# A change to a kernel

A Trainium2 kernel in raw Bass. Each change is traced through the code before it is run; then its result is given, and at the end why.

## The inputs

From the reference program:

~~~python
D_MODEL = 1024
BATCH = 1
SEQ = 512
DEPTH = 1
GLA_HEADS = 4
GLA_DK_HEAD = 64
GLA_DV_HEAD = 128
GLA_DK = GLA_HEADS * GLA_DK_HEAD
GLA_DV = GLA_HEADS * GLA_DV_HEAD
GLA_GATE_RANK = 16
GLA_GATE_TAU = 16.0
GLA_CHUNK = 64
SWA_Q_HEADS = 8
SWA_KV_HEADS = 2
SWA_HEAD_DIM = 64
SWA_WINDOW = 128
SWA_BLOCK = 128
SWA_Q_DIM = SWA_Q_HEADS * SWA_HEAD_DIM
SWA_KV_DIM = SWA_KV_HEADS * SWA_HEAD_DIM
POOL_GROUPS = 4
POOL_GROUP_DIM = 128
POOL_DIM = POOL_GROUPS * POOL_GROUP_DIM
POOL_WINDOWS = (2, 4, 8, 16)
N_BRANCHES = 3
D_FF = 2816
CONV_WIDTH = 3
RMS_EPS = 1e-6
SPLIT_SIZES = (GLA_DK, GLA_DK, GLA_DV, GLA_GATE_RANK, GLA_DV,
               SWA_Q_DIM, SWA_KV_DIM, SWA_KV_DIM,
               POOL_DIM,
               N_BRANCHES * D_MODEL)
N_IN = sum(SPLIT_SIZES)
SPLIT_POINTS = tuple(int(v) for v in np.cumsum(SPLIT_SIZES)[:-1])
DEPTH_2 = 2
CHUNK = 64
QBLOCK = 128
N_A = DEPTH_2 // 2
N_B = DEPTH_2 - N_A
FOX_HEADS = 16
FOX_HEAD_DIM = 64
MLA_HEADS = 16
CONV_W = 3
def setup_inputs(seed=0):
    out = dict(first_inputs(seed))
    for name, value in second_inputs(seed + 1).items():
        if name != "x":
            out[name + "_2"] = value
    return out
def setup_inputs(seed=0):
    import zlib
    import numpy as np
    out = dict(_drawn_inputs(seed))
    spreads = {}
    factors = {'gla_b_gate': 2.723,
     'swa_sinks': 6.131,
     'ffn_conv_b': 6.574,
     'fox_norm_2': 8.0,
     'kv_in_norm_2': 8.0,
     'kv_norm_2': 8.0,
     'mla_norm_2': 8.0,
     'q_norm_2': 8.0,
     'ffn_norm_2': 7.84,
     'ffn_conv_b_2': 8.0,
     'final_norm_2': 2.839}
    for name, (base, spread) in spreads.items():
        noise = np.random.default_rng([zlib.crc32(name.encode()), seed]).standard_normal(out[name].shape)
        drawn = base * np.exp(spread * noise) if base else spread * noise
        out[name] = __import__('jax').numpy.asarray(drawn.astype(out[name].dtype))
    for name, factor in factors.items():
        out[name] = (out[name] * factor).astype(out[name].dtype)
    return out
~~~

## The kernel

This version passes the check below. Parts that the changes do not touch are left out, as marked.

~~~python
from contextlib import ExitStack
import numpy as np
import concourse.bass as bass
from concourse import mybir
ALU = mybir.AluOpType
ACT = mybir.ActivationFunctionType
AX = mybir.AxisListType
F32 = mybir.dt.float32
F32R = mybir.dt.float32r
BF16 = mybir.dt.bfloat16
U8 = mybir.dt.uint8
P = 128
T = 512
NT = T // P
D = 1024
KD = D // P
# ... lines 17 to 35 left out
    first = [("g", POOL, 0), ("g", POOL, 1), ("y", POOL, 0), ("y", POOL, 1), ("g", POOL, 2), ("g", POOL, 3),
             ("y", POOL, 2), ("g", POOL, 4), ("g", POOL, 5), ("y", POOL, 3), ("y", POOL, 4), ("g", POOL, 6),
             ("y", POOL, 5), ("y", POOL, 6), ("g", POOL, 7), ("g", SWA, 0), ("y", POOL, 7),
             ("g", SWA, 1), ("g", SWA, 2), ("g", SWA, 3), ("g", SWA, 4)]
# ... lines 40 to 51 left out
ROWS = ((1, 384, 128), (2, 0, 256), (1, 0, 384), (0, 0, 512))
# ... lines 53 to 56 left out
COLS = ((0, 0, 512), (1, 0, 384), (2, 0, 256), (1, 384, 128))
# ... lines 58 to 65 left out
        col, out = 0, []
        for group, matrix, first, blocks in parts:
# ... lines 68 to 71 left out
    def whole(group, blocks=KD):
        for first in range(0, blocks, BLOCKS):
# ... lines 74 to 85 left out
    for first in range(0, KD, 2):
# ... lines 87 to 132 left out
    for first in range(0, MLA_H, BLOCKS):
# ... lines 134 to 139 left out
CHUNK_PARTS, PARTS, DONE, FREED = [], {}, {}, []
_n = 0
for _chunk in linear_plan():
    for _group, _, _first, _blocks, _col in _chunk:
# ... lines 144 to 153 left out
def bank_table():
    bank, prior, last, turn = {}, {}, {}, 0
# ... lines 156 to 164 left out
        bank[group], prior[group] = b, last.get(b, 0)
        last[b] = DRAIN[group]
    return bank, prior
BANK, PRIOR = bank_table()
# ... lines 169 to 182 left out
NCONST = _at
def on_chip_model(nc, xT, weights, params, consts, masks16, masks8, gate_up, pool_w, rope, resets, outT):
    with ExitStack() as ctx:
        def sem(name):
            return ctx.enter_context(nc.semaphore(name))
# ... lines 188 to 206 left out
        X = keep("X", [P, KD, T])
        PAR = keep("PAR", [P, NPARAM])
        CON = keep("CON", [P, NCONST])
        M16 = keep("M16", [P, 5 * P], BF16)
        poolw_at = keep.at
        POOLW = keep("POOLW", [P, 4, P])
        RSTD = keep("RSTD", [P, T])
        sumsq_at = keep.at
        SUMSQ = keep("SUMSQ", [P, T])
        sq_at = keep.at
        SQ = keep("SQ", [P, 2, T])
        WARM = keep("WARM", [P, 1])
        RCOL = keep("RCOL", [P, NT])
# ... lines 220 to 229 left out
        NMX = mix("NMX", [P, 8])
        DS = mix("DS", [P, 8])
        ES = mix("ES", [P, 8])
        SSUM = mix("SSUM", [P, 8])
# ... lines 234 to 281 left out
        FB = nc.alloc_sbuf_tensor_at("FB", [P, KD, T], F32, offset=hh_at)
# ... lines 283 to 346 left out
        assert max(r.at for r in (mix, tmp, ffn, fox, mla)) <= arena + ARENA
        ps = ctx.enter_context(nc.psum_tensor("ps", [P, 8, T], F32))
        EX = ps[:, 6:8, :].rearrange("p a t -> p (a t)")
        par_in, w_in, x_in = sem("par_in"), [sem(f"w_in{s}") for s in range(RING)], [sem(f"x_in{n}") for n in range(KD // 2)]
        low_lo, second_in = sem("low_lo"), sem("second_in")
        const_in, first_in, first_hi = sem("const_in"), sem("first_in"), sem("first_hi")
        w_hi, w_lo = sem("w_hi"), sem("w_lo")
        lin_done, drained = sem("lin_done"), sem("drained")
        h_hi, h_lo, sq_done, sumsq, cleared = sem("h_hi"), sem("h_lo"), sem("sq_done"), sem("sumsq"), sem("cleared")
        stat_done, ln_done, rstd_done, x_done = sem("stat_done"), sem("ln_done"), sem("rstd_done"), sem("x_done")
        col_done, col_read = sem("col_done"), sem("col_read")
        g_l, g_z, g_act, g_dve = sem("g_l"), sem("g_z"), sem("g_act"), sem("g_dve")
        g_ex, g_dec, g_lev, g_s, g_sel = sem("g_ex"), sem("g_dec"), sem("g_lev"), sem("g_s"), sem("g_sel")
        g_kd, g_kt, g_kdt, g_ds, g_st, g_qe = (sem(n) for n in ("g_kd", "g_kt", "g_kdt", "g_ds", "g_st", "g_qe"))
        g_o, g_sq, g_ss, g_ln, g_rg, g_silu, g_r, g_hi = (
            sem(n) for n in ("g_o", "g_sq", "g_ss", "g_ln", "g_rg", "g_silu", "g_r", "g_hi"))
        s_s, s_m, s_e, s_p, s_t, s_turned, s_o, s_hi, s_y, s_dve = (
            sem(n) for n in ("s_s", "s_m", "s_e", "s_p", "s_t", "s_turned", "s_o", "s_hi", "s_y", "s_dve"))
        s_vt, s_values = sem("s_vt"), sem("s_values")
        p_dve, p_d, p_o, p_hi, p_y = (sem(n) for n in ("p_dve", "p_d", "p_o", "p_hi", "p_y"))
        gated, mer_dve, merged, merged_tiles = (sem(n) for n in ("gated", "mer_dve", "merged", "merged_tiles"))
        tap, conv_done, act_done, ffn_dve, acts = (sem(n) for n in ("tap", "conv_done", "act_done", "ffn_dve", "acts"))
        post_dve = sem("post_dve")
        a_s, a_m, a_e, a_p, a_t, a_pt, a_o, a_hi, a_rs = (
            sem(n) for n in ("a_s", "a_m", "a_e", "a_p", "a_t", "a_pt", "a_o", "a_hi", "a_rs"))
        f_act, f_dve, f_qk, f_v, f_y = (sem(n) for n in ("f_act", "f_dve", "f_qk", "f_v", "f_y"))
        fq_hi, fk_hi, f_cum = (sem(n) for n in ("fq_hi", "fk_hi", "f_cum"))
        m_rot, m_dve, lat_hi, lat_done, m_y, cs_in = (
            sem(n) for n in ("m_rot", "m_dve", "lat_hi", "lat_done", "m_y", "cs_in"))
        q_hi, k_hi, kr_hi, rope_hi, head_ready = (sem(n) for n in ("q_hi", "k_hi", "kr_hi", "rope_hi", "head_ready"))
# ... lines 377 to 384 stand in the diff
                [("mixpre", 8, 8), ("mixpost", 8, 0), ("ffnpre0", 8, 8), ("ffnpost", 8, 0), ("fox", 8, 8),
                 ("ffnpre1", 8, 8), ("kvin", 8, 8), ("kvn", 2, 0), ("mla", 0, 8), ("qn", 6, 0), ("ffnpre2", 8, 8),
                 ("final", 8, 0)]):
            SQ_AT[site], HH_AT[site] = n_sq, n_hh
            n_sq, n_hh = n_sq + squares, n_hh + tiles
        for k, site in enumerate(["mixpre", "mixpost", "ffnpre0", "ffnpost", "fox", "ffnpre1", "kvin", "kvn", "qn",
# ... lines 391 to 396 stand in the diff
            return CON[:, CONST[name] + at:CONST[name] + at + n]
        ident, ones = con("ident", P), con("ones", P)
# ... lines 399 to 405 stand in the diff
            def __init__(self, eng, s, start=0):
                self.eng, self.s, self.n = eng, s, start
            def __call__(self, ins):
# ... lines 409 to 413 left out
        def _(sp):
# ... lines 415 to 419 left out
            for n in range(KD // 2):
                if n == 0:
                    sp.dma_start(X[:, 0, :], xT[:, 0, :]).then_inc(x_in[0], 16)
                    sp.dma_start(RAW[:, 0, 0:PIECE], weights[0, :, 0:PIECE]).then_inc(first_in, 16)
                    sp.dma_start(X[:, 1, :], xT[:, 1, :]).then_inc(second_in, 16)
                else:
                    sp.dma_start(X[:, 2 * n:2 * n + 2, :], xT[:, 2 * n:2 * n + 2, :]).then_inc(x_in[n], 16)
# ... lines 427 to 444 left out
            for n, half in enumerate(TOKEN_HALVES):
                for j in range(0, KD, 2):
                    sp.wait_ge(out_ready, n * KD + j + 2)
                    sp.dma_start(outT[:, j:j + 2, half], X[:, j:j + 2, half]).then_inc(out_done, 16)
# ... lines 449 to 452 left out
        def _(pool):
# ... lines 454 to 467 left out
        def _(pe):
# ... lines 469 to 481 left out
            def part(name, at, hi, lo, ready=None, tiles=None):
                c, first, blocks, col = PARTS[name][at]
                begin, end = tiles or (first, first + blocks)
# ... lines 485 to 497 left out
            def first_tile(names, hi, lo, site):
                for name in names:
                    c, _, _, col = PARTS[name][0]
# ... lines 501 to 506 left out
                for name in names:
                    c, _, _, col = PARTS[name][0]
                    pe.matmul(ps[:, BANK[name], :], WHI[:, c % RING, col:col + P], lo[0], start=False, stop=False
                              ).then_inc(lin_done, 1)
            def low_part(at, hi, lo, ready):
                c, first, blocks, col = PARTS["low"][at]
                for n in range(blocks):
# ... lines 514 to 516 left out
                    if k:
                        pe.matmul(ps[0:16, BANK["low"], :], WHI[:, c % RING, w:w + 16], lo[k], start=False, stop=False,
                                  skip_group_check=True)
                    mm = pe.matmul(ps[0:32, BANK["low"], :], WHI[:, c % RING, w:w + 32], hi[k], start=k == 0,
                                   stop=k == KD - 1, skip_group_check=True)
                    if k == 0:
                        pe.matmul(ps[0:16, BANK["low"], :], WHI[:, c % RING, w:w + 16], lo[k], start=False, stop=False,
                                  skip_group_check=True)
# ... lines 525 to 528 left out
            def token_part(name, at, width, hi, lo, last, rows, ready=None):
                c, first, blocks, col = PARTS[name][at]
# ... lines 531 to 533 left out
                for n, r in enumerate(rows):
                    o, q = ps[:, BANK[name], n * width:(n + 1) * width], slice(r * P, (r + 1) * P)
                    for m in range(blocks // per):
# ... lines 537 to 544 left out
            def first_token_tile(names, hi, lo, site):
                slot = PARTS[names[0]][0][0] % RING
                for r, name in enumerate(names):
# ... lines 548 to 551 left out
                    pe.matmul(ps[:, BANK[name], :], hi[0][:, q], WHI[:, slot, 0:T], start=True, stop=False)
                    pe.matmul(ps[:, BANK[name], :], hi[0][:, q], WLO[:, slot, 0:T], start=False, stop=False)
                pe.wait_ge(h_lo, HH_AT[site] + 1)
                for r, name in enumerate(names):
                    q = slice(r * P, (r + 1) * P)
                    pe.matmul(ps[:, BANK[name], :], lo[0][:, q], WHI[:, slot, 0:T], start=False, stop=False
                              ).then_inc(lin_done, 1)
# ... lines 559 to 572 stand in the diff
                return h_lo, HH_AT[site]
            M_, CQ_, L_ = (as_tiles(MH), as_tiles(ML)), (as_tiles(CQH), as_tiles(CQL)), (as_tiles(LH), as_tiles(LL))
            FO_, MO_ = (as_tiles(FOH), as_tiles(FOL)), (as_tiles(MOH), as_tiles(MOL))
            branches = [(as_tiles(a), as_tiles(b)) for a, b in ((YGH, YGL), (YSH, YSL), (YPH, YPL))]
            def by_token_scale(site):
                pe.wait_ge(rstd_done, STAT_AT[site] + 1)
                for n in range(NT):
                    mm = pe.matmul(ps[:, 7, n:n + 1], RSTD[0:1, n * P:(n + 1) * P], CON[0:1, CONST["ones"]:CONST["ones"] + 1],
                                   start=True, stop=True)
                mm.then_inc(col_done, 1)
            def gla_scores(level):
                if level:
                    pe.wait_ge(g_lev, level)
                for pair in range(2):
                    if level:
                        pe.wait_ge(g_sel, 4 * (level - 1) + 2 * pair + 2)
                    for n in range(pair * 2, pair * 2 + 2):
                        for a in range(2):
                            for v in range(2):
                                rows = slice(v * 64, v * 64 + 64)
                                if level:
                                    at = slice(a * T + n * P, a * T + (n + 1) * P)
                                    k_, q_ = KT[rows, at], QT[rows, at]
                                else:
                                    k_, q_ = FT[rows, F_K + a, n * P:(n + 1) * P], FT[rows, F_Q + a, n * P:(n + 1) * P]
# ... lines 598 to 600 left out
            def gla_turn_keys():
                pe.wait_ge(g_kd, 1)
                for n in range(NT):
                    pe.wait_ge(g_sel, NT * len(LEVELS) + n + 1)
                for n in range(NT):
# ... lines 606 to 609 left out
            def gla_states():
                pe.wait_ge(g_kdt, 2)
                for c in range(NCHUNK - 1):
                    rows, n = slice(c % 2 * 64, c % 2 * 64 + 64), c // 2
# ... lines 614 to 618 left out
            def gla_outputs():
                pe.wait_ge(g_st, 2 * (NCHUNK - 1))
                pe.wait_ge(g_qe, 1)
                for a in range(2):
                    for h in (2 * a, 2 * a + 1):
                        for n in range(NT):
                            pe.matmul(ps[:, 2 + h, n * P:(n + 1) * P], GV[:, n, h * P:(h + 1) * P],
                                      ATT[:, h % 2 * 2 + n // 2, n % 2 * 2 + a, :], start=n == 0, stop=False,
                                      skip_group_check=True)
                    for c in range(1, NCHUNK):
                        for h in (2 * a, 2 * a + 1):
                            rows = slice(h % 2 * 64, h % 2 * 64 + 64)
# ... lines 631 to 634 left out
            def gla_sum(h):
# ... lines 636 to 640 left out
                pe.matmul(ps[:, 6 + h % 2, :], ones, SQ[:, h % 2, :], start=True, stop=True).then_inc(g_ss, 1)
# ... lines 642 to 649 left out
            def swa_scores(n):
# ... lines 651 to 657 left out
                for h in (0, 4, 1, 5, 2, 6, 3, 7):
                    v, g = h // SWA_G, h % SWA_G
                    rows = slice(v * 64, v * 64 + 64)
                    keys = 2 if n else 1
                    mm = pe.matmul(ps[:, 2 + h // 2, h % 2 * 256 + (2 - keys) * P:h % 2 * 256 + 256],
                                   FT[rows, F_SQ + g, n * P:(n + 1) * P],
                                   FT[rows, F_SK, (n + 1 - keys) * P:(n + 1) * P], start=False, stop=True,
                                   skip_group_check=True)
# ... lines 666 to 798 left out
            part("wout.0", 0, *M_, (merged_tiles, 0), (0, 6))
            part("wout.1", 0, *M_, None, (0, 6))
            part("wout.0", 0, *M_, (merged_tiles, 0), (6, KD))
# ... lines 802 to 809 stand in the diff
                if f == 0:
                    first_tile(UP0_HEAD, *h, site)
                    for k in range(1, KD):
                        for n, name in enumerate(UP0_HEAD):
# ... lines 814 to 818 left out
                    if q == 0:
                        stats(site, 8)
                    group(f"val{f}.{q}", *h)
# ... lines 822 to 829 stand in the diff
                        bank, col, length = ROWS[i]
                        own = ps[:, B + bank, col + i * P:col + (i + 1) * P]
                        for m, (q_, k_) in enumerate(pairs):
                            pe.matmul(ps[:, B + bank, col:col + length], q_[:, i * P:(i + 1) * P], k_[:, 0:length],
                                      start=m == 0, stop=False)
                        mm = pe.matmul(own, M16[:, 0:P], M16[:, full * P:(full + 1) * P], start=False, stop=True)
                    mm.then_inc(a_s, 1)
            def turn(n, B, probs):
                pe.wait_ge(a_p, n + 1)
                for bank, tiles in ((0, (0,)), (1, (1, 3)), (2, (2,))):
                    for j in tiles:
                        _, col, _ = COLS[j]
                        for i in range(j, NT):
                            rb, rc, _ = ROWS[i]
                            at = rb * T + rc + j * P
                            mm = pe.transpose(ps[:, B + bank, col + (i - j) * P:col + (i - j + 1) * P],
                                              probs[:, at:at + P], ident)
                    mm.then_inc(a_t, 1)
            def weigh(n, out, turned, values):
                pe.wait_ge(a_pt, n * 3 + 3)
                for j in range(NT):
                    bank, col, length = COLS[j]
                    mm = pe.matmul(out[:, j * P:T], values(j), turned[:, bank * T + col:bank * T + col + length],
                                   start=j == 0, stop=j == NT - 1)
                mm.then_inc(a_o, 1)
            first_token_tile([f"fv0.{r}" for r in range(NT)], *H, "fox")
            part("foxf", 0, *H)
            for k in range(1, KD):
                for r in range(NT):
# ... lines 859 to 867 left out
            def fox_scores(p, h):
                B, r = 2 + 3 * h, p % 2
                for i in (3, 2, 0, 1):
                    bank, col, _ = ROWS[i]
                    pe.matmul(ps[:, B + bank, col + i * P:col + (i + 1) * P], M16[:, 0:P], M16[:, 2 * P:3 * P],
                              start=BANK_START[i], stop=False, skip_group_check=True)
                for tiles in BY_BANK:
                    for i in tiles:
                        bank, col, length = ROWS[i]
# ... lines 877 to 880 left out
            def fox_pair(p, r):
# ... lines 882 to 901 left out
                for j in range(NT):
                    bank, col, length = COLS[j]
                    for h in range(2):
                        half = slice(64 * h, 64 * h + 64)
# ... lines 906 to 936 left out
            def mla_scores(n):
# ... lines 938 to 940 left out
                for i in (3, 2, 0, 1):
                    bank, col, _ = ROWS[i]
# ... lines 943 to 947 left out
                for tiles in BY_BANK:
                    for i in tiles:
                        bank, col, length = ROWS[i]
                        products = ([(qh, kh), (ql, kh), (qh, kl)] if i else [(QNF[:, odd, :], KNP[:, odd, :])]) + turned
                        for m, (q_, k_) in enumerate(products):
                            mm = pe.matmul(ps[:, 2 + 3 * odd + bank, col:col + length], q_[:, i * P:(i + 1) * P],
                                           k_[:, 0:length], start=False, stop=m == len(products) - 1,
                                           skip_group_check=True)
# ... lines 956 to 1007 left out
            for j in range(2, KD):
                group(f"mlao.{j}", *MO_)
            ffn(2)
# ... lines 1011 to 1019 stand in the diff
                        w = slice((k - first) * P, (k - first + 1) * P)
                        weights_ready(c, w.stop)
                        mm = split_mm(ps[:, LAST_BANK[n], half], WHI[:, c % RING, w], WLO[:, c % RING, w],
# ... lines 1023 to 1033 stand in the diff
            def casts(last):
                for c in range(cast[0], min(last + 1, CHUNKS)):
                    slot, cols = c % RING, chunk_cols(c)
                    act.wait_ge(w_in[slot], 16 * (c // RING + 1))
                    act.activation(WHI[:, slot, 0:cols], RAW[:, slot, 0:cols], ACT.Copy).then_inc(w_hi, 1)
                cast[0] = max(cast[0], last + 1)
            def apart():
                act.sem_inc(waited, 1)
            def product(name):
                act.wait_ge(drained, DRAIN[name])
            def root(site, n, target):
                at = STAT_AT[site]
                act.wait_ge(stat_done, at + 1)
# ... lines 1047 to 1052 stand in the diff
                act.wait_ge(warm, warmed[0])
            def square(j, slot, source, site):
                act.wait_ge(sumsq, j + (SQ_AT[site] + 1))
                apart()
                act.activation(SQ[:, slot, :], source, ACT.Square).then_inc(sq_done, 1)
            def h_tile(j, slot, gain, site, squares=True):
                apart()
                act.activation(H_OF.get(site, H)[0][j], tile(X, j), ACT.Copy, scale=par(gain, j)).then_inc(h_hi, 1)
                if squares:
                    square(j, slot, tile(X, j), site)
            def fb_square(stage, j, site):
                if j < KD - 1:
# ... lines 1065 to 1071 stand in the diff
            def each_tile(body, n=KD):
                for i in range(0, n // 2):
                    for k in range(2):
                        body(i * 2 + k, k)
            act.wait_ge(cleared, 1)
            act.activation(RSTD[:, 0:1], SUMSQ[:, 0:1], ACT.Square).then_inc(warm, 1)
            act.wait_ge(warm, 1)
            act.wait_ge(par_in, 16)
            for n in range(KD // 2):
# ... lines 1081 to 1092 left out
                for j in (2 * n, 2 * n + 1):
                    square(j, j % 2, tile(X, j), "mixpre")
            casts(chunk_of("v.0", 0))
            root("mixpre", D, RSTD)
            def gla_level(level):
                act.wait_ge(g_ex, level)
                act.activation(EX, EX, ACT.Exp).then_inc(g_dec, 1)
# ... lines 1100 to 1103 left out
            act.activation(GL[:, :], GL[:, :], ACT.Exp, scale=-1.0).then_inc(g_act, 1)
            act.wait_ge(g_act, 2)
            act.activation(GL[:, :], GL[:, :], ACT.Ln, bias=con("one")).then_inc(g_act, 1)
# ... lines 1107 to 1120 left out
            act.activation(EBL[:, :, :], BC[:, :].rearrange("p (a c s) -> p a c s", a=2, s=GLA_CHUNK)[:, :, :, GLA_CHUNK - 1],
                           ACT.Exp).then_inc(g_act, 1)
# ... lines 1123 to 1125 left out
            act.activation(EX, BC[:, :], ACT.Exp).then_inc(g_dec, 1)
            casts(chunk_of("r1"))
            def pool_hi(g):
                act.wait_ge(p_o, g + 1)
                act.activation(YPH[:, g, :], ps[:, POOLED_BANK[g], :], ACT.Copy, scale=par("pscale", g)).then_inc(p_hi, 1)
                casts(chunk_of("r1") + g + 1)
            act.wait_ge(s_vt, 1)
            act.activation(SV[:, :, :], ps[:, 6, :].rearrange("p (n f) -> p n f", n=NT), ACT.Copy).then_inc(s_values, 1)
# ... lines 1134 to 1137 left out
            act.activation(TR[:, :, :], FT[:, F_R:F_R + 4, :], ACT.Tanh, scale=0.5).then_inc(g_silu, 1)
# ... lines 1139 to 1151 left out
            def head_log(h):
                act.wait_ge(g_ss, h + 1)
                act.activation(RG4[:, h, :], ps[:, 6 + h % 2, :], ACT.Ln, bias=con("eps"), scale=1.0 / P).then_inc(g_ln, 1)
# ... lines 1155 to 1165 left out
            act.activation(RG4[:, :, :], RG4[:, :, :], ACT.Exp, scale=-0.5).then_inc(g_rg, 1)
# ... lines 1167 to 1171 left out
            def swa_exp(n):
                act.wait_ge(s_m, 2 * n + 2)
                for h in range(8):
                    act.activation(SP[:, h, :], ps[:, 2 + h // 2, h % 2 * 256:(h % 2 + 1) * 256], ACT.Exp,
                                   bias=NMX[:, h:h + 1], accum_out=SSUM[:, h:h + 1])
                act.activation(ES[:, :], DS[:, :], ACT.Exp).then_inc(s_e, 1)
# ... lines 1178 to 1216 left out
                if j < 6:
                    gate(GLA, j + 2)
                casts(chunk_of(f"y0.{j}") + RING - 1)
# ... lines 1220 to 1226 stand in the diff
                if 2 <= j < KD - 1:
                    casts(chunk_of("gate0.0", j + 1))
            casts(chunk_of("gate0.3"))
            root("ffnpre0", D, RSTD)
# ... lines 1231 to 1233 left out
            def ffn(f, down_body):
                func = ACT.Gelu_apprx_tanh if f == 0 else ACT.Silu
                for q in range(KF):
                    act.wait_ge(acts, q + (KF * f + 1))
                    for m, name in enumerate((f"gate{f}.{q}", f"val{f}.{q}")):
# ... lines 1239 to 1242 left out
                        act.activation(CV[:, m, :], U[:, m, 2:2 + T], ACT.Identity, bias=par(f"conv{f}", at + 3),
                                       scale=par(f"conv{f}", at + 2)).then_inc(tap, 1)
# ... lines 1245 to 1248 left out
                for j in range(KD if f < 2 else KD - 1):
                    casts(chunk_of(f"down{f}.{j}") + 3 if f or j < KD - 1 else chunk_of("fv0.0", 1))
                    if f:
                        product(f"down{f}.{j}")
# ... lines 1253 to 1259 stand in the diff
                if 2 <= j < KD - 1:
                    casts(chunk_of("foxf", j + 1))
            casts(chunk_of("fv1.0", 1))
            root("fox", D, RSTD)
            casts(chunk_of("fv1.0", 2))
            def softmax_exp(n, r, B, probs):
                for b, tiles in enumerate(BY_BANK):
                    act.wait_ge(a_m, n * 3 + (b + 1))
                    for i in tiles:
                        bank, col, length = ROWS[i]
                        last = act.activation(probs[:, bank * T + col:bank * T + col + length],
                                              ps[:, B + bank, col:col + length], ACT.Exp, bias=NM[:, r, i:i + 1],
                                              accum_out=SUM[:, r, i:i + 1])
                    last.then_inc(a_e, 1)
            def copy_turned(n, B, turned):
                for b, length in enumerate((T, T, 2 * P)):
# ... lines 1276 to 1281 left out
            act.activation(FZ[:, 1, :], FZ[:, 1, :], ACT.Exp, scale=-1.0).then_inc(f_act, 1)
            act.wait_ge(f_act, 2)
            act.activation(FZ[:, 1, :], FZ[:, 1, :], ACT.Ln, bias=con("one")).then_inc(f_act, 1)
            early_table(ACT.Exp)
# ... lines 1286 to 1289 left out
            def query_parts(p):
                product(f"fq.{p}")
                for h in range(2):
                    half = slice(64 * h, 64 * h + 64)
# ... lines 1294 to 1296 left out
            def key_parts(p):
                product(f"fk.{p}")
                for h in range(2):
                    half = slice(64 * h, 64 * h + 64)
# ... lines 1301 to 1345 left out
            for j in range(QLORA_K):
                casts(chunk_of(f"dq.{j}") + 3)
                product(f"dq.{j}")
                act.activation(CQH[:, j, :], CQ[:, j, :], ACT.Copy, scale=par("qn", j)).then_inc(lat_hi, 1)
# ... lines 1350 to 1358 left out
            def rotated_hi(p):
                act.wait_ge(m_rot, p + 2)
                for h in range(2):
                    half = slice(64 * h, 64 * h + 64)
# ... lines 1363 to 1411 left out
            for j in range(KD):
                casts(chunk_of(f"mlao.{j}") + 3)
                product(f"mlao.{j}")
# ... lines 1415 to 1420 stand in the diff
            for j in range(KD - 1):
                act.activation(X[:, j, late], X[:, j, late], ACT.Copy, scale=par("final", j)).then_inc(late_gain, 1)
            for n, half in enumerate(TOKEN_HALVES):
                act.wait_ge(half_x, n + 1)
                act.activation(SQ[:, 1, half], X[:, KD - 1, half], ACT.Square).then_inc(half_sq, 1)
                if n:
                    act.wait_ge(half_sq, 2)
# ... lines 1428 to 1439 stand in the diff
            dve.sem_inc(acts, 1)
            dve.sem_inc(f_y, 1)
            dve.sem_inc(m_y, 2)
            clears = [0]
            def mul(out, a, b):
                return dve.tensor_tensor(out, a, b, ALU.mult)
            def stt(out, a, scalar, b, op0, op1):
                return dve.scalar_tensor_tensor(out, a, scalar, b, op0, op1)
            def clear_sum(site):
                if STAT_AT[site]:
                    dve.wait_ge(stat_done, STAT_AT[site])
                dve.memset(SUMSQ[:, :], 0.0).then_inc(cleared, 1)
                dve.wait_ge(cleared, STAT_AT[site] + 1)
            def add_square(j, slot, site):
                dve.wait_ge(sq_done, j + (SQ_AT[site] + 1))
                dve.wait_ge(sumsq, j + (SQ_AT[site] + 2))
                dve.tensor_tensor(SUMSQ[:, :], SUMSQ[:, :], SQ[:, slot, :], ALU.add).then_inc(sumsq, 1)
            def lo_tile(j, gain, site):
                dve.wait_ge(h_hi, j + (HH_AT[site] + 1))
                hi, lo = H_OF.get(site, H)
                stt(lo[j], tile(X, j), par(gain, j), hi[j].bitcast(F32), ALU.mult, ALU.subtract).then_inc(h_lo, 1)
            def scale_known(site):
                dve.wait_ge(rstd_done, STAT_AT[site] + 1)
# ... lines 1463 to 1481 left out
            def drain(name, out, factor=None):
                dve.wait_ge(lin_done, DONE[name])
                if factor is None:
                    mul(out, ps[:, BANK[name], :], RSTD[:, :]).then_inc(drained, 1)
                else:
                    stt(out, ps[:, BANK[name], :], factor, RSTD[:, :], ALU.mult, ALU.mult).then_inc(drained, 1)
            def drain_rows(name, out, r, rcol):
                dve.wait_ge(lin_done, DONE[name])
                dve.tensor_scalar(out, ps[:, BANK[name], :], rcol[:, r:r + 1], None, ALU.mult).then_inc(drained, 1)
            def col_scale(count):
                dve.wait_ge(col_done, count)
                dve.tensor_copy(RCOL[:, :], ps[:, 7, 0:NT]).then_inc(col_read, 1)
                dve.wait_ge(col_read, count)
            def drain_by_token(name, out, rows, width, rcol):
                n = rows[1] - rows[0]
                dve.wait_ge(lin_done, DONE[name])
                mul(out, ps[:, BANK[name], :].rearrange("p (n w) -> p n w", n=n),
                    rcol[:, rows[0]:rows[1]].unsqueeze(2).broadcast_to([P, n, width])).then_inc(drained, 1)
# ... lines 1500 to 1680 left out
            def swa_max(n):
# ... lines 1682 to 1684 left out
                dve.tensor_scalar(NMX[:, :], MX[:, :], -1.0, None, ALU.mult).then_inc(s_m, 1)
                dve.tensor_tensor(DS[:, :], par("sink", 0, 8), MX[:, :], ALU.subtract).then_inc(s_m, 1)
            def swa_normalise(n):
# ... lines 1688 to 1690 left out
                mul(SP[:, :, :], SP[:, :, :], DEN[:, :].unsqueeze(2).broadcast_to([P, 8, 2 * P])).then_inc(s_p, 1)
# ... lines 1692 to 1730 left out
            def ffn(f):
# ... lines 1732 to 1734 left out
                for q in range(KF):
                    for m, name in enumerate((f"gate{f}.{q}", f"val{f}.{q}")):
                        drain(name, U[:, m, 2:2 + T])
                    for m in range(2):
                        dve.wait_ge(tap, q * 2 + (2 * KF * f + m + 1))
                        at = q * 8 + 4 * m
                        steps(stt(CV[:, m, :], U[:, m, 1:1 + T], par(f"conv{f}", at + 1), CV[:, m, :],
                                  ALU.mult, ALU.add))
                        last = stt(CV[:, m, :], U[:, m, 0:T], par(f"conv{f}", at), CV[:, m, :], ALU.mult, ALU.add)
# ... lines 1744 to 1747 left out
                    dve.wait_ge(act_done, q + (KF * f + 1))
                    steps(mul(CV[:, 1, :], CV[:, 0, :], CV[:, 1, :]))
                    hi, lo = ACTS[f]
# ... lines 1751 to 1761 stand in the diff
                scaled(0)
                added(0)
                scaled(1)
# ... lines 1765 to 1771 left out
            def into_x(stage, site, gain, tiles=KD):
                clear_sum(site)
                for j in range(tiles):
                    name = f"{stage}.{j}"
                    dve.wait_ge(lin_done, DONE[name])
                    dve.tensor_tensor(tile(X, j), tile(X, j), ps[:, BANK[name], :], ALU.add).then_inc(drained, 1)
# ... lines 1778 to 1780 left out
            def into_fb(stage, site):
                clear_sum(site)
                for j in range(KD):
# ... lines 1784 to 1787 left out
                    dve.tensor_scalar(tile(FB, j), ps[:, BANK[name], :], 1.0, None, ALU.mult).then_inc(drained, 1)
                    if j < KD - 1:
                        add_square(j, j % 2, site)
            into_fb("wout", "mixpost")
            post_norm("mixpost", "ffnpre0", 0)
            ffn(0)
            into_fb("down0", "ffnpost")
            post_norm("ffnpost", "fox", KD)
            def row_maxima(n, r, B):
                for b, tiles in enumerate(BY_BANK):
                    dve.wait_ge(a_s, n * 3 + (b + 1))
                    for i in tiles:
                        bank, col, length = ROWS[i]
# ... lines 1801 to 1803 left out
            def normalise(n, r, probs):
                dve.wait_ge(a_e, n * 3 + 3)
                dve.reciprocal(RS[:, r, :], SUM[:, r, :]).then_inc(a_rs, 1)
                dve.wait_ge(a_rs, n + 1)
                for i in range(NT):
                    bank, col, length = ROWS[i]
# ... lines 1810 to 1814 left out
            for r in range(NT):
                drain_rows(f"fv0.{r}", FV[:, r, 0:512], r, RCOL)
            drain("foxf", FZ[:, 0, :])
            dve.wait_ge(drained, DRAIN["foxf"])
            dve.tensor_scalar(FZ[:, 0, :], FZ[:, 0, :], par("bfox"), None, ALU.add).then_inc(f_dve, 1)
            dve.memset(ONES[:, :], 1.0).then_inc(f_cum, 1)
            dve.wait_ge(f_cum, 1)
            for target, first, h in ((QA, 96, 0), (KA, 64, 0), (QA, 32, 1), (KA, 0, 1)):
                rows = slice(first, first + 32)
# ... lines 1824 to 1847 left out
            def key_rest(p):
# ... lines 1849 to 1851 left out
                for own, other, h in ((*HALVES, 0), (*HALVES[::-1], 1)):
                    last = dve.tensor_tensor(KA[own, p % 2, h, 1, :], KFULL[own, :],
# ... lines 1854 to 1944 left out
            def drain_values(p, half):
                rows = (2 * half, 2 * half + 2)
# ... lines 1947 to 2017 left out
            into_x("down2", "final", None, KD - 1)
            def last_add(n):
                half = TOKEN_HALVES[n]
# ... lines 2021 to 2043 stand in the diff
    return w.reshape(w.shape[0] // P, P, w.shape[1]).transpose(1, 0, 2).reshape(P, -1)
def weight_chunks(i):
    w_in = i["w_in"][0]
    r = np.arange
    at = np.cumsum([0, 256, 256, 512, 16, 512, 512, 128, 128, 512, 3072])
# ... lines 2049 to 2052 left out
    low_w = np.zeros((D, P), np.float32)
# ... lines 2054 to 2069 left out
    for j in range(KD):
        for b in range(3):
            put(f"g{b}.{j}", w_in, gates + b * D + j * P)
# ... lines 2073 to 2075 left out
        put(f"fk.{j}", fox, D + j * P)
# ... lines 2077 to 2086 left out
    for first in range(0, P, FOX_H):
        gate[:, first:first + FOX_H] = fox[:, 3 * D:3 * D + FOX_H]
    put("foxf", gate, 0)
    for half in range(2):
# ... lines 2091 to 2105 left out
        for _, matrix, first, blocks, col in parts:
# ... lines 2107 to 2120 left out
    for first in range(0, P, FOX_H):
# ... lines 2122 to 2128 left out
def constants():
    con = np.zeros((P, NCONST), np.float32)
# ... lines 2131 to 2159 left out
def kernel(**inputs):
# ... lines 2161 to 2163 left out
    con, masks16, masks8, rope, resets = constants()
# ... lines 2165 to 2182 left out
~~~

## The check

Each version is built for the chip and then run in the instruction-level simulator with its race detector on. The run must end, and the outputs must be finite and agree with the reference within bounds. A version can fail by a data race, a semaphore race, a deadlock, NaN or inf, wrong values, a read of memory that it has not written, or a refusal by the build. The simulator fills memory that was never written with NaN and refuses most reads of bytes that still belong to an earlier tile.

## Change 1, to the kernel above

~~~diff
--- before.py
+++ after.py
@@ -377,8 +377,9 @@
         waited, warm, zeroed = sem("waited"), sem("warm"), sem("zeroed")
         out_done, out_ready = sem("out_done"), sem("out_ready")
         late_gain = sem("late_gain")
-        half_done, half_x, half_sq, half_sum, half_ln, half_rstd, last_table = (
-            sem(n) for n in ("half_done", "half_x", "half_sq", "half_sum", "half_ln", "half_rstd", "last_table"))
+        half_done, half_x, half_sq, half_sum, half_std, half_inv, half_rstd = (
+            sem(n) for n in ("half_done", "half_x", "half_sq", "half_sum", "half_std", "half_inv", "half_rstd"))
+        inverted = sem("inverted")
         SQ_AT, HH_AT, STAT_AT = {}, {}, {}
         n_sq = n_hh = 0
         for k, (site, squares, tiles) in enumerate(
@@ -391,6 +392,7 @@
                                   "ffnpre2", "final"]):
             STAT_AT[site] = k
         SITES = list(STAT_AT)
+        SITES_BY_TOKEN = ("mixpost", "ffnpost")
         def par(name, at=0, n=1):
             return PAR[:, bass.ds(PARAM[name] + at, n)]
         def con(name, n=1, at=0):
@@ -399,7 +401,7 @@
         def tile(t, j):
             return t[:, bass.ds(j, 1), :].rearrange("p a n -> p (a n)")
         TOKEN_HALVES = (slice(0, T // 2), slice(T // 2, T))
-        LAST_BANK, HALF_SUM = (BANK[f"down2.{KD - 1}"], 5), (7, 6)
+        LAST_BANK, HALF_SUM, HALF_COL = (BANK[f"down2.{KD - 1}"], 5), (7, 6), (T // 2, 0)
         def chunk_cols(c):
             return max(col + blocks * P for _, _, _, blocks, col in CHUNK_PARTS[c])
         class Steps:
@@ -559,14 +561,28 @@
             def stats(site, n):
                 pe.wait_ge(sumsq, SQ_AT[site] + n + 2)
                 pe.matmul(ps[:, 7, :], ones, SUMSQ[:, :], start=True, stop=True).then_inc(stat_done, 1)
-            def stats_in_two(site, n):
+            def token_sums(bank, col, squares, blocks, first, last):
+                for n, b in enumerate(blocks):
+                    mm = pe.matmul(ps[:, bank, col + n:col + n + 1], squares[:, b * P:(b + 1) * P], ones[:, 0:1],
+                                   start=first and n == 0, stop=last, skip_group_check=True)
+                return mm
+            def spread(bank, blocks):
+                for b in blocks:
+                    mm = pe.matmul(ps[:, bank, b * P:(b + 1) * P], RCOL[:, b:b + 1].broadcast_to([P, P]), ident,
+                                   start=True, stop=True)
+                return mm
+            def keep_clock(bank, n):
+                for _ in range(n):
+                    pe.matmul(ps[:, bank, :], M16[:, 0:P], M16[:, 0:T], start=True, stop=True)
+            def token_stats(site, n):
                 pe.wait_ge(sumsq, SQ_AT[site] + n + 1)
-                pe.matmul(ps[:, 7, :], ones, SUMSQ[:, :], start=True, stop=False)
+                token_sums(6, 0, SUMSQ, range(NT), True, False)
                 pe.wait_ge(sq_done, SQ_AT[site] + n)
-                pe.matmul(ps[:, 7, :], ones, SQ[:, (n - 1) % 2, :], start=False, stop=True).then_inc(stat_done, 1)
-            def keep_clock(n):
-                for _ in range(n):
-                    pe.matmul(ps[:, 6, :], M16[:, 0:P], M16[:, 0:T], start=True, stop=True)
+                token_sums(6, 0, SQ[:, (n - 1) % 2, :], range(NT), False, True).then_inc(stat_done, 1)
+                keep_clock(7, 3)
+                pe.wait_ge(inverted, 1 + SITES_BY_TOKEN.index(site))
+                spread(7, range(NT)).then_inc(rstd_done, 1)
+                keep_clock(6, 10)
             def h_ready(site):
                 pe.wait_ge(h_lo, HH_AT[site] + KD)
             def by_tile(site):
@@ -802,8 +818,7 @@
             part("wout.1", 0, *M_, None, (6, KD))
             for j in range(2, KD):
                 group(f"wout.{j}", *M_)
-            stats_in_two("mixpost", 8)
-            keep_clock(24)
+            token_stats("mixpost", 8)
             def ffn(f):
                 site = f"ffnpre{f}"
                 h = H_OF.get(site, H)
@@ -822,8 +837,7 @@
                 for j in range(KD if f < 2 else KD - 1):
                     group(f"down{f}.{j}", *ACTS[f], (acts, 1 + KF * f) if j == 0 else None)
             ffn(0)
-            stats_in_two("ffnpost", 8)
-            keep_clock(24)
+            token_stats("ffnpost", 8)
             def causal_scores(B, pairs, full):
                 for tiles in BY_BANK:
                     for i in tiles:
@@ -1011,9 +1025,11 @@
             last, (hi, lo) = f"down2.{KD - 1}", ACTS[2]
             bank_free(last)
             def last_sum(n):
-                half = TOKEN_HALVES[n]
                 pe.wait_ge(half_sq, n + 1)
-                pe.matmul(ps[:, HALF_SUM[n], half], ones, SQ[:, 1, half], start=False, stop=True).then_inc(half_sum, 1)
+                token_sums(HALF_SUM[n], HALF_COL[n], SQ[:, 1, :], (2 * n, 2 * n + 1), False, True).then_inc(half_sum, 1)
+            def half_spread(n):
+                pe.wait_ge(half_inv, n + 1)
+                spread(HALF_SUM[n], (2 * n, 2 * n + 1)).then_inc(half_rstd, 1)
             for n, half in enumerate(TOKEN_HALVES):
                 for c, first, blocks, _ in PARTS[last]:
                     for k in range(first, first + blocks):
@@ -1023,11 +1039,14 @@
                                       hi[k][:, half], lo[k][:, half], k == 0, k == KF - 1)
                         if n and k == 6:
                             pe.wait_ge(sumsq, SQ_AT["final"] + KD + 1)
-                            for m, part_ in enumerate(TOKEN_HALVES):
-                                pe.matmul(ps[:, HALF_SUM[m], part_], ones, SUMSQ[:, part_], start=True, stop=False)
+                            for m in range(2):
+                                token_sums(HALF_SUM[m], HALF_COL[m], SUMSQ, (2 * m, 2 * m + 1), True, False)
                             last_sum(0)
+                        if n and k == 9:
+                            half_spread(0)
                 mm.then_inc(half_done, 1)
             last_sum(1)
+            half_spread(1)
         @block.scalar
         def _(act):
             cast, warmed = [0], [1]
@@ -1047,6 +1066,10 @@
                 act.activation(target[:, :], ps[:, 7, :], ACT.Ln, bias=con("eps"), scale=1.0 / n).then_inc(ln_done, 1)
                 act.wait_ge(ln_done, at + 1)
                 act.activation(target[:, :], target[:, :], ACT.Exp, scale=-0.5).then_inc(rstd_done, 1)
+            def deviation(site, n):
+                at = STAT_AT[site]
+                act.wait_ge(stat_done, at + 1)
+                act.activation(RCOL[:, :], ps[:, 6, 0:NT], ACT.Sqrt, bias=con("eps"), scale=1.0 / n).then_inc(ln_done, 1)
             def early_table(func):
                 warmed[0] += 1
                 act.activation(WARM[:, :], con("one"), func).then_inc(warm, 1)
@@ -1065,7 +1088,7 @@
                     product(f"{stage}.{j}")
                     square(j, j % 2, tile(FB, j), site)
                     if j == KD - 2:
-                        early_table(ACT.Ln)
+                        early_table(ACT.Sqrt)
                 else:
                     act.wait_ge(lin_done, DONE[f"{stage}.{j}"])
                     square(j, j % 2, ps[:, BANK[f"{stage}.{j}"], :], site)
@@ -1220,7 +1243,7 @@
             for j in range(KD):
                 casts(chunk_of(f"wout.{j}") + 3)
                 fb_square("wout", j, "mixpost")
-            root("mixpost", D, RSTD)
+            deviation("mixpost", D)
             for j in range(KD):
                 act.wait_ge(x_done, j + 1)
                 h_tile(j, j % 2, "ffnpre0", "ffnpre0")
@@ -1253,7 +1276,7 @@
                     down_body(j)
             ffn(0, lambda j: fb_square("down0", j, "ffnpost"))
             casts(chunk_of("fv0.0", 2))
-            root("ffnpost", D, RSTD)
+            deviation("ffnpost", D)
             for j in range(KD):
                 act.wait_ge(x_done, j + (KD + 1))
                 h_tile(j, j % 2, "fox", "fox")
@@ -1415,6 +1438,7 @@
                 h_tile(j, j % 2, "ffnpre2", "ffnpre2")
             root("ffnpre2", D, RSTD)
             ffn(2, lambda j: square(j, j % 2, tile(X, j), "final"))
+            early_table(ACT.Sqrt)
             act.wait_ge(sumsq, SQ_AT["final"] + KD - 1)
             late = TOKEN_HALVES[1]
             act.wait_ge(sq_done, SQ_AT["final"] + KD - 1)
@@ -1428,12 +1452,8 @@
                     act.activation(X[:, KD - 1, half], X[:, KD - 1, half], ACT.Copy, scale=par("final", KD - 1)
                                    ).then_inc(late_gain, 1)
                 act.wait_ge(half_sum, n + 1)
-                act.activation(RSTD[:, half], ps[:, HALF_SUM[n], half], ACT.Ln, bias=con("eps"), scale=1.0 / D).then_inc(half_ln, 1)
-                act.wait_ge(half_ln, n + 1)
-                act.activation(RSTD[:, half], RSTD[:, half], ACT.Exp, scale=-0.5).then_inc(half_rstd, 1)
-                if n == 0:
-                    act.activation(WARM[:, :], con("one"), ACT.Ln).then_inc(last_table, 1)
-            act.wait_ge(last_table, 1)
+                act.activation(RCOL[:, 2 * n:2 * n + 2], ps[:, HALF_SUM[n], HALF_COL[n]:HALF_COL[n] + 2], ACT.Sqrt,
+                               bias=con("eps"), scale=1.0 / D).then_inc(half_std, 1)
         @block.vector
         def _(dve):
             dve.sem_inc(sumsq, 2)
@@ -1751,11 +1771,13 @@
                     steps(dve.tensor_scalar(hi[q], CV[:, 1, :], 1.0, None, ALU.mult))
                     dve.tensor_tensor(lo[q], CV[:, 1, :], hi[q].bitcast(F32), ALU.subtract).then_inc(acts, 1)
             def post_norm(site, nxt, done):
+                dve.sem_inc(sumsq, 1)
+                dve.wait_ge(ln_done, STAT_AT[site] + 1)
+                dve.reciprocal(RCOL[:, :], RCOL[:, :]).then_inc(inverted, 1)
                 clear_sum(nxt)
-                dve.sem_inc(sumsq, 1)
                 scale_known(site)
                 def scaled(j):
-                    stt(tile(FB, j), tile(FB, j), par(site, j), RSTD[:, :], ALU.mult, ALU.mult).then_inc(post_dve, 1)
+                    stt(tile(FB, j), tile(FB, j), par(site, j), ps[:, 7, :], ALU.mult, ALU.mult).then_inc(post_dve, 1)
                 def added(j):
                     dve.wait_ge(post_dve, j + (done + 1))
                     dve.tensor_tensor(tile(X, j), tile(X, j), tile(FB, j), ALU.add).then_inc(x_done, 1)
@@ -2021,23 +2043,28 @@
                 dve.wait_ge(half_done, n + 1)
                 dve.tensor_tensor(X[:, KD - 1, half], X[:, KD - 1, half], ps[:, LAST_BANK[n], half], ALU.add
                                   ).then_inc(half_x, 1)
+            def last_inverse(n):
+                dve.wait_ge(half_std, n + 1)
+                dve.reciprocal(RCOL[:, 2 * n:2 * n + 2], RCOL[:, 2 * n:2 * n + 2]).then_inc(half_inv, 1)
             def last_scaled(n, tiles):
                 half = TOKEN_HALVES[n]
                 dve.wait_ge(half_x, n + 1)
                 dve.wait_ge(half_rstd, n + 1)
                 for j in tiles:
-                    stt(X[:, j, half], X[:, j, half], par("final", j), RSTD[:, half], ALU.mult, ALU.mult
+                    stt(X[:, j, half], X[:, j, half], par("final", j), ps[:, HALF_SUM[n], half], ALU.mult, ALU.mult
                         ).then_inc(out_ready, 1)
             late = TOKEN_HALVES[1]
             last_add(0)
+            last_inverse(0)
             last_scaled(0, range(6))
             last_add(1)
             last_scaled(0, range(6, KD))
+            last_inverse(1)
             dve.wait_ge(late_gain, KD)
             dve.wait_ge(half_rstd, 2)
             for first, end in ((0, 4), (4, 6), (6, 8)):
                 rows = X[:, first:end, late]
-                dve.tensor_tensor(rows, rows, RSTD[:, late].unsqueeze(1).broadcast_to([P, end - first, T // 2]), ALU.mult
+                dve.tensor_tensor(rows, rows, ps[:, HALF_SUM[1], late].unsqueeze(1).broadcast_to([P, end - first, T // 2]), ALU.mult
                                   ).then_inc(out_ready, end - first)
 def groups_of(w, cols):
     w = w[:, cols]
~~~

### Trace

1. Inventory, in the diff's order.
 - Semaphores: `half_ln` and `last_table` go; `half_std`, `half_inv` and `inverted` are new.
 - `SITES_BY_TOKEN` and `HALF_COL = (256, 0)` are new.
 - PE: `token_sums`, `spread` and `token_stats` replace `stats_in_two` (banks 6 and 7, SUMSQ, SQ, RCOL). `keep_clock` takes a bank.
 - PE tail: `last_sum` uses one-column sums; `half_spread` writes banks 7 and 6.
 - ACT: `deviation` writes RCOL from bank 6 with Sqrt; table warm-ups change; the tail writes RCOL.
 - DVE `post_norm`: `sem_inc(sumsq, 1)` moves ahead of every wait, a reciprocal is added, and scaling reads bank 7.
 - DVE tail: `last_inverse` is new, and scale factors come from banks 7 and 6.

2. Arithmetic of `token_sums`. The stationary operand is `squares[:, b*P:(b+1)*P]` and the moving operand is `ones[:, 0:1]`, so output row m of column n is the sum over features for token 128b+m. Only n = 0 of the first call has start=True, clearing the bank's bits; columns 1 to 3 find clear bits and overwrite. The second call accumulates into all four. The Trainium skill's PSUM page states this add-or-overwrite behaviour. The sums are right.

3. Arithmetic of `spread`. The stationary operand is RCOL[k, b] repeated over m, and the moving operand is the identity, so out[m, n] = RCOL[n, b]. Each of the 128 output columns gets its token's factor on every partition. Blocks 0 to 3 fill columns 0:512. Later start=True flags clear bits and leave data, so earlier blocks survive. RCOL holds 1/sqrt(mean+eps) after the reciprocal, matching the old exponent -0.5.

4. Does the mid-kernel handshake deadlock? PE raises `stat_done`; ACT `deviation` waits for it and raises `ln_done`; DVE waits `STAT_AT[site] + 1` and raises `inverted`; PE waits 1 for mixpost and 2 for ffnpost, then raises `rstd_done`. Each link precedes its waiter's next dependence. `rstd_done` still rises once per site, so `scale_known` keeps its value. No cycle.

5. Banks in that handshake. ACT reads bank 6 while `keep_clock(7, 3)` writes bank 7. `spread(7, ...)` is on the same PE queue after those. `keep_clock(6, 10)` follows `inverted`, hence follows ACT's read. DVE then reads bank 7 while PE writes 6. The next full-bank `stats` waits for squares derived from `x_done`, which follow the scaled tiles. These accesses are ordered.

6. The moved increment. Before, `clear_sum(nxt)` came first, and it waits `stat_done` at `STAT_AT[nxt]`. PE raises that only after `pe.wait_ge(sumsq, SQ_AT[site] + n + 1)`, so the substitute increment could never serve that same wait. Now `dve.sem_inc(sumsq, 1)` is the first instruction of `post_norm`.

7. Values by hand with S = SQ_AT[site]. The base is S+2. `into_fb` makes adds j = 0 to 6. After adds 0 to 5 sumsq is S+8, and after add 6 it is S+9. PE's `token_stats` waits for S+8+1 = S+9 and then reads SUMSQ. With add 6 in flight the count is S+8, and the moved increment also makes it S+9. Two different increments can meet this wait.

8. Does anything on DVE hold the increment until add 6 ends? Add 6 waits sumsq S+8 before it starts, which covers add 5 only. At j = 7 the visible write is `dve.tensor_scalar(tile(FB, j), ...)`, with no add. Waiting on lin_done for the stage's group 7 is a wait on PE's product, not on add 6. Lines 1784 to 1787 are partly left out; a wait there on ACT's last square would not help either: `square(7)` waits sumsq S+8, so it too covers only adds 0 to 5. The printed lines have no wait for S+9 on DVE before the increment.

9. Can queue order close it? The Trainium skill's PSUM page says sequencer-only instructions wait only for prior ones to be dispatched, and a trailing sequencer increment is not a completion signal. `sem_inc` is attached to no engine operation. The kernel also guards consecutive SUMSQ adds with explicit waits, so completion is not assumed from program order. The suspicion stands, at mixpost and again at ffnpost. Timing would often hide it, since add 6 is issued before the last product drains.

10. Does the early increment harm ACT's next squares? `square(1)` of the next site writes SQ slot 1, which PE reads for the last square. ACT already waited `stat_done` in `deviation`, after PE's reading. That side is closed.

11. Tail, first half. At k = 6 PE writes sums for half 0 at bank 7 columns 256:258 and for half 1 at bank 6 columns 0:2, then adds SQ after `half_sq` 1. ACT writes RCOL[:, 0:2], DVE inverts after `half_std` 1, and PE at k = 9 waits `half_inv` 1 and fills bank 7 columns 0:256. DVE has issued `last_inverse(0)` before `last_scaled(0, ...)`, so PE is not left waiting. DVE then reads bank 7 after `half_rstd` 1.

12. Tail, second half. `last_sum(1)` waits `half_sq` 2; ACT reads bank 6, DVE inverts RCOL[:, 2:4], and PE fills bank 6 columns 256:512. The three final multiplies read `ps[:, 6, late]` after `half_rstd` 2. Each DVE instruction has one PSUM tensor, which is legal. RCOL columns of the halves are disjoint.

13. Weighing. Values, banks and the handshakes close. The open place is the moved `sem_inc(sumsq, 1)`, which may satisfy PE's wait in place of the seventh add. The unordered read of SUMSQ is its consequence; the root is an increment unordered with a wait. The forecast is a semaphore race at mixpost, with some chance that the checker treats the increment as ordered behind the add.

Verdict before the run: it fails with a semaphore race (chance of passing: 33 in 100).

### Result

The version failed with a semaphore race.

~~~text
SemaphoreRace: DVE (I-16989) increments semaphore 121:sumsq from 17 to 18 and is not ordered after PE (I-4399)'s wait for it >= 17, which can be met by DVE (I-16985) (incremented it to 17) and also by this update: on hardware the wait may pass after either.
~~~

## Trying a fix

Step 7 found this fault. For mixpost S is 8: I-16985 is add 6 reaching 17, I-16989 the moved `dve.sem_inc(sumsq, 1)` reaching 18, and I-4399 the PE wait for S+9 = 17. The increment must follow that wait; DVE's `ln_done` wait supplies this, for ffnpost too.

~~~diff
--- before.py
+++ after.py
@@ -1772,6 +1772,6 @@
                     dve.tensor_tensor(lo[q], CV[:, 1, :], hi[q].bitcast(F32), ALU.subtract).then_inc(acts, 1)
             def post_norm(site, nxt, done):
+                dve.wait_ge(ln_done, STAT_AT[site] + 1)
                 dve.sem_inc(sumsq, 1)
-                dve.wait_ge(ln_done, STAT_AT[site] + 1)
                 dve.reciprocal(RCOL[:, :], RCOL[:, :]).then_inc(inverted, 1)
                 clear_sum(nxt)
~~~

PE raises `stat_done` only after its `sumsq` wait, ACT raises `ln_done` after that, and DVE now increments after `ln_done`. The chain needs nothing from the delayed increment: the last square waits only for S+8. Totals stay the same, and the next site's squares follow `x_done`. What remains is a second fault in the token sums, RCOL, banks 6 and 7 or the tail, which the first run may have hidden; their printed waits look complete. Chance of passing: 85 in 100.

The patched version passed the check.

The run confirms that the `sumsq` race is gone and that no other fault shows; the patched version was not run on a chip. The patch cures the fault and gives up only the increment's place ahead of a wait that follows anyway. "The increment must follow that wait" is too strong: ordering it after add 6, by a DVE wait for `sumsq` at S+9 (17 at mixpost), would also do. Its old place after `clear_sum(nxt)` is safe because it does follow PE's wait.

## Why change 1 failed

The deciding rule is that an increment large enough to meet a `>=` wait in place of one that the wait counted must be ordered after that wait, or after the increments that it counted. The message shows the first half, and the second is how such waits are judged. Before the change `clear_sum(nxt)` protected these lines through its wait for `stat_done`. On a chip PE could read SUMSQ before the seventh add has landed and produce wrong norms. That is possible when add 6 is still in flight as the increment lands; it was not run.

The trace in hindsight. Steps 6 to 9 hold and decided it. Step 8 rested partly on left-out lines of `into_fb`; the message settles that nothing there orders the increment. It also settles step 13's doubt whether the checker treats the increment as ordered behind the add. Step 9 named ffnpost too; the repair is in the shared `post_norm`, so it covers both. The patched version's pass supports, for the checker only, the closings on banks, sums and the tail.

To carry over. When a bare semaphore increment that stands in for a skipped operation is moved ahead of a wait, check that it is still ordered after every lower-valued wait on the semaphore or after the increments which that wait counts, reckoning the value with the last real increment in flight.
